# A change to a kernel

A Trainium2 kernel in raw Bass. Each change is traced through the code before it is run; then its result is given, and at the end why.

## The inputs

From the reference program:

~~~python
D_MODEL = 1024
BATCH = 1
SEQ = 512
DEPTH = 2
EPS = 1e-6
HEAD_DIM = 64
Q_BLOCK = 128
LRU_WIDTH = 512
LRU_BLOCKS = 8
LRU_BLOCK = LRU_WIDTH // LRU_BLOCKS
CONV_WIDTH = 4
LRU_C = 8.0
NSA_HEADS = 8
NSA_KV_GROUPS = 2
NSA_HPG = NSA_HEADS // NSA_KV_GROUPS
CMP_LEN = 32
CMP_STRIDE = 16
CMP_HIDDEN = 128
SLC_LEN = 64
SLC_TOPN = 8
WIN = 512
FORCE_SCORE = 1e4
DSA_HEADS = 16
DSA_KV_HEADS = 2
DSA_HPG = DSA_HEADS // DSA_KV_HEADS
IDX_HEADS = 8
IDX_DIM = 64
IDX_TOPK_MAX = 256
D_FF = -(-8 * D_MODEL // (3 * 256)) * 256
NSA_Q = NSA_HEADS * HEAD_DIM
NSA_KV = NSA_KV_GROUPS * HEAD_DIM
IN0_SIZES = (LRU_WIDTH, LRU_WIDTH, NSA_Q, NSA_KV, NSA_KV, NSA_KV, NSA_KV, NSA_KV, NSA_KV, NSA_HEADS * 3)
IN0 = sum(IN0_SIZES)
MIX0 = LRU_WIDTH + NSA_Q
IN1_SIZES = (DSA_HEADS * HEAD_DIM, DSA_KV_HEADS * HEAD_DIM, DSA_KV_HEADS * HEAD_DIM, IDX_HEADS * IDX_DIM, IDX_DIM, IDX_HEADS)
IN1 = sum(IN1_SIZES)
MIX1 = DSA_HEADS * HEAD_DIM
A_WIDTH = D_MODEL // 2
CHUNK = 128
BLOCK = 128
def setup_inputs(seed=0):
    out = dict(first_inputs(seed))
    for name, value in second_inputs(seed + 1).items():
        if name != "x":
            out[name + "_2"] = value
    return out
def setup_inputs(seed=0):
    import zlib
    import numpy as np
    out = dict(_drawn_inputs(seed))
    spreads = {}
    factors = {'l0_norm_mix': 3.32,
     'l0_norm_ffn': 2.95,
     'l0_mod_b': 2.993,
     'l0_conv_b': 4.936,
     'l0_lru_ba': 8.0,
     'l0_lru_bx': 8.0,
     'l0_cmp_pe_k': 7.447,
     'l0_cmp_w1_k': 2.783,
     'l0_cmp_w2_k': 2.684,
     'l1_norm_mix': 3.877,
     'l1_norm_ffn': 2.92,
     'l1_mod_b': 4.042,
     'even_norm_g_2': 3.423,
     'even_b_in_2': 3.221,
     'even_v_ln_g_2': 8.0,
     'even_v_ln_b_2': 8.0,
     'even_b_s_2': 6.364,
     'even_conv_b_2': 3.26,
     'even_conv_ln_g_2': 16.002,
     'even_conv_ln_b_2': 16.433,
     'odd_norm_g_2': 8.0,
     'ffn_norm_g_2': 3.054,
     'ffn_conv_b_2': 3.133,
     'final_norm_g_2': 8.092}
    for name, (base, spread) in spreads.items():
        noise = np.random.default_rng([zlib.crc32(name.encode()), seed]).standard_normal(out[name].shape)
        drawn = base * np.exp(spread * noise) if base else spread * noise
        out[name] = jnp.asarray(drawn.astype(out[name].dtype))
    for name, factor in factors.items():
        out[name] = (out[name] * factor).astype(out[name].dtype)
    return out
~~~

## The kernel

This version passes the check below. Parts that the changes do not touch are left out, as marked.

~~~python
from contextlib import ExitStack
import numpy as np
import concourse.bass as bass
from concourse import mybir
F32 = mybir.dt.float32
F32R = mybir.dt.float32r
ALU = mybir.AluOpType
ACT = mybir.ActivationFunctionType
AX_X = mybir.AxisListType.X
P = 128
D = 1024
T = 512
# ... lines 13 to 23 left out
LC = LRU // P
# ... lines 25 to 28 left out
RING = 4
# ... lines 30 to 32 left out
FFN_PANELS = 2 * FC + KB * len(PARTS)
# ... lines 34 to 36 left out
P_AGATE = P_Q0 + 4
P_KS, P_KW, P_VS, P_VW = range(P_AGATE + LC, P_AGATE + LC + 4)
P_OUT0 = P_VW + 1
P_FFN0 = P_OUT0 + KB
# ... lines 41 to 44 left out
P_Q1 = P_K1 + 1
P_OUT1 = P_Q1 + KB
P_FFN1 = P_OUT1 + KB
P_AG = P_FFN1 + FFN_PANELS
P_V2 = P_AG + 8
P_U = P_V2 + 4
P_OUT2 = P_U + 4
P_TAP = P_AG + 4
TAPS_WITH = {P_TAP + _n: taps for _n, taps in enumerate((2, 2, 2, 2, 2, 4, 2, 4, 4, 2))}
POOL_TAPS = sum(TAPS_WITH.values())
# ... lines 55 to 60 left out
P_OUT3 = P_V3 + KB
P_FFN3 = P_OUT3 + KB
N_PANELS = P_FFN3 + FFN_PANELS
assert P_VS % 2 == 0
# ... lines 65 to 80 left out
for _p in range(MOD_UNTIL):
    _beside_up = _p >= P_FFN0 and (_p - P_FFN0) % (2 * 8 + KB) < 2 * 8
    _last_down = _p >= MOD_UNTIL - KB
    if FIRST_PAIR <= _p < FIRST_PAIR + 8 or _p in (P_OUT0, P_OUT0 + 1, P_OUT0 + 2, P_OUT0 + 4) \
# ... lines 85 to 88 left out
SCORES_AHEAD = 3
PICKED_BEFORE, PICKED_FIRST = 30, 32
COLS = {}
# ... lines 92 to 102 left out
def build(nc, A):
    with ExitStack() as ctx:
# ... lines 105 to 112 left out
        def sem(name):
            return ctx.enter_context(nc.semaphore(name))
        bank = [ctx.enter_context(nc.psum_tensor(f"bank{n}", [P, 512], F32)) for n in range(8)]
# ... lines 116 to 165 left out
        first_mods = [sb(f"first_mods{n}", [P, 4, KB * P], at=at)
                      for n, at in enumerate((hx + 16 * 1024, gx, gx + 16 * 1024, vx))]
# ... lines 168 to 180 left out
        probT = s("probT", [P, 4, T], 16)
# ... lines 182 to 277 left out
        silu_ready = sem("silu_ready")
        cgate_ready = sem("cgate_ready")
        prod_ready = sem("prod_ready")
        f_hi_ready = sem("f_hi_ready")
        f_lo_ready = sem("f_lo_ready")
        score_ready = sem("score_ready")
        masked_ready = sem("masked_ready")
        exp_ready = sem("exp_ready")
# ... lines 286 to 291 stand in the diff
        ot_hi = sem("ot_hi")
        ot_lo = sem("ot_lo")
        spexp = sem("spexp")
        conv_ready = sem("conv_ready")
        lgate_done = sem("lgate_done")
        lsig_ready = sem("lsig_ready")
        ltanh_ready = sem("ltanh_ready")
        lsqrt_ready = sem("lsqrt_ready")
# ... lines 300 to 358 left out
        def taps_beside(p):
            start = 1 + sum(n for q, n in TAPS_WITH.items() if q < p)
# ... lines 361 to 374 left out
        ADD_AT = [SQ_AT[r] - KB * (r > 0) - sum(q < r for q in LAST_BY_PE) for r in range(12)]
# ... lines 376 to 409 left out
        UNITS = (UNITS0, UNITS1, UNITS2)
        N_UNIT = len(UNITS0)
        N_STEP = 4 * KB
        assert all(len(units) == N_UNIT and sum(map(len, units)) == N_STEP for units in UNITS)
        STEP_AT = [[sum(map(len, units[:n])) for n in range(N_UNIT + 1)] for units in UNITS]
        def steps_of(run, n):
            out, off = [], 0
            for step, (i, c, br) in enumerate(UNITS[run][n], STEP_AT[run][n]):
# ... lines 418 to 421 left out
        def masked_count(run, n, w, b):
            at, size = STEP_AT[run][n], len(UNITS[run][n])
            return 2 * (N_STEP * run + at) + b * size + w + 1
# ... lines 425 to 431 left out
            n = P * (i + 1)
            if run == 0:
                return (ksT, kwT)[br - 1][rows_of(b), 0:n]
            return k1[rows_of(b), 0:n] if run == 1 else k3[rows_of(b), c, 0:n]
        def v_of(run, c, br, b, j):
            if run == 0:
                return vtok0[:, j, P * (br - 1) + HD * b:P * (br - 1) + HD * b + HD]
            if run == 1:
# ... lines 440 to 446 stand in the diff
        def out_bank(run, i, c):
            if run == 1 and i == 1:
                return bank[4 + c // 2 % 2]
            return bank[4 + c % 2]
        def out_column(run, i, c):
            return P * (c % 2) if run == 1 and i == 1 else P * i
        ENDED = ({4 + 5 * c: (c,) for c in range(4)},
                 {},
                 {5 * m + n: (2 * m + w,) for m in range(KB // 2) for w, n in enumerate((2, 4))})
# ... lines 456 to 459 left out
        OT_AT = [sum(len(parts) for of in ENDED[:run] for parts in of.values()) for run in range(3)]
# ... lines 461 to 468 left out
        def events_until(run, n):
            return OT_AT[run] + sum(len(parts) for at, parts in ENDED[run].items() if at <= n)
# ... lines 471 to 482 left out
                return out_bank(1, 1, c)[:, 0:2 * P].rearrange("p (c t) -> p c t", c=2)
            return out_bank(1, i, c)[:, P * i:P * i + (2 * P if i == 2 else P)]
        def row_of(n, b, off, w):
            return prob[:, PROB_SLOT[n % PROB_STEPS], b, off:off + w]
        def out_landed(run, k):
            c = k - FIRST_OUT[run]
            last = max(n for n in ENDED[run] if any(part == c or run == 1 and part in ((c, 1), (c - 1, 1)) and part[0] // 2 == c // 2
                                                    for part in ENDED[run][n]))
# ... lines 491 to 504 stand in the diff
                if after is not None:
                    sp_.wait_ge(lo_ready, after)
                sp_.dma_start(raw[:, p % RING if slot is None else slot, :], A["panels"][p])\
                    .then_inc(raw_landed[p % RING if slot is None else slot], 16)
            def load_block(w, b, after=None):
                if after is not None:
                    sp_.wait_ge(mod_summed, after)
                sp_.dma_start(modraw[:, w, :], A["blocks"][b]).then_inc(mod_landed[w], 16)
# ... lines 513 to 529 left out
            n = (N_PANELS - p_first) // 4
# ... lines 531 to 533 left out
            for p in range(p_first + 4 * n, N_PANELS):
                load_raw(p, after=p - RING + 1)
        @block.gpsimd
        def _(pool):
            def split_lo(p, slot):
                pool.wait_ge(hi_ready, p + 1)
                pool.tensor_tensor(w_lo[:, slot, :], raw[:, slot, :], w_hi[:, slot, :].bitcast(F32), ALU.subtract)\
                    .then_inc(lo_ready, 1)
            def split_from(p0, n):
                if n >= RING:
                    with pool.Fori(0, n // RING) as it:
                        for j in range(RING):
                            split_lo(it * RING + (p0 + j), (p0 + j) % RING)
                for p in range(p0 + n // RING * RING, p0 + n):
                    split_lo(p, p % RING)
            def weights(run, n):
                steps = steps_of(run, n)
                pool.wait_ge(factor_ready, N_UNIT * run + n + 1)
                for step, off, i, _, _ in steps:
                    w, u = P * (i + 1), stat_at(run, step, 0)
                    both = prob[:, PROB_SLOT[n % PROB_STEPS], :, off:off + w]
                    m = pool.tensor_tensor(both, both, stat[:, 2, u:u + 2].rearrange("p (b o) -> p b o", o=1)
                                           .broadcast_to((P, 2, w)), ALU.mult)
                m.then_inc(weights_ready, 1)
            def attention(run):
                for n in range(EARLY[run], N_UNIT):
                    weights(run, n)
# ... lines 561 to 563 left out
                pool.wait_ge(y_hi, c + 1)
                of = (2, 3, 0, 1)[c]
                pool.tensor_tensor(h_lo[:, of, :], ya[:, of, :], h_hi[:, of, :].bitcast(F32), ALU.subtract).then_inc(y_lo, 1)
            for n in range(KB // 2):
                pool.wait_ge(squares_ready, 2 * n + 2)
                pool.tensor_tensor(sq0[:, 2 * n, :], sq0[:, 2 * n, :], sq0[:, 2 * n + 1, :], ALU.add).then_inc(two_added, 1)
            split_from(0, 3)
            pool.wait_ge(rb0_ready, 1)
            for k in range(2, KB):
# ... lines 573 to 586 stand in the diff
                    pool.wait_ge(idx_scaled, n + 1)
                    pool.drain()
# ... lines 589 to 595 stand in the diff
            split_from(P_AG, P_TAP + RING - P_AG)
            for p in range(P_TAP + RING, P_OUT2 + RING):
                split_lo(p, p % RING)
                for k in taps_beside(p - RING):
                    pool.wait_ge(tap_made, k)
                    pool.tensor_tensor(cout[:, 1, :], cout[:, 1, :], tapped[:, k % 2, :], ALU.add).then_inc(tap_added, 1)
                    pool.drain()
# ... lines 603 to 610 stand in the diff
                pe.matmul(out, w_h, m_h, start=start, stop=False)
                pe.matmul(out, w_h, m_l, start=False, stop=False)
                return pe.matmul(out, w_l, m_h, start=False, stop=stop)
            def first_block(n):
                pe.wait_ge(first_landed[n], 16)
                if n > 2:
                    pe.wait_ge(mods_ready, n)
                for k in range(KB):
                    m = pe.matmul(FIRST_COLUMN[:, n:n + 1], first_mods[n][:, 0, P * k:P * k + P], csil[:, k:k + 1],
# ... lines 620 to 703 left out
            def column_sums_twice():
                pe.wait_ge(acc_ready, 5)
                for w, of in enumerate((acc, acc2)):
# ... lines 707 to 710 left out
            def ffn(layer, p0, r):
                f, p = FC * layer, p0
                up, down = UP_FROM[layer], DOWN_FROM[layer]
                for n, size in enumerate(PARTS):
# ... lines 715 to 721 left out
                    elif n == 0:
# ... lines 723 to 734 left out
            def attention(run, p_out, last_panels=None):
                at = N_UNIT * run
                def scores(n):
                    if run == 0 and n == 0:
                        pe.wait_ge(bank_free, P_VS)
                        pe.wait_ge(cpt_copied, 2)
                    if run == 1 and n == 0:
                        pe.wait_ge(bank_free, P_Q1 + 1)
                        pe.wait_ge(relu_ready, 2 * len(INDEX))
                    if run == 1 and n == 1:
                        pe.wait_ge(v1t_ready, 1)
                    if n == EVICTED_FOR[run]:
# ... lines 747 to 754 stand in the diff
                                          k_of(run, i, c, br, b), start=True, stop=True)
                            if w == len(UNITS[run][n]) - 1:
# ... lines 757 to 767 stand in the diff
                    if n in BANK_FREE[run]:
                        pe.wait_ge(ot_lo, events_until(run, BANK_FREE[run][n]) if run == 1 else OT_AT[run] + BANK_FREE[run][n])
                    if run == 0 and n % 5 == 0:
                        c = n // 5
                        for b in range(2):
# ... lines 773 to 779 stand in the diff
                            for b in range(2):
                                m = pe.matmul(out[rows_of(b), to:to + P], v_of(run, c, br, b, j),
                                              probT[:, 2 * (n % 2) + b, off + P * j:off + P * j + P],
                                              start=(run > 0 and j == 0), stop=(j == i and (run > 0 or n % 5 == 4)))
                    m.then_inc(pv_done, 1)
                def out_part(p, ks):
                    slot, (m_hi, m_lo) = p % RING, OUT_IN[run]
                    if ks[0] == 0:
                        pe.wait_ge(lo_ready, p + 1)
                        pe.wait_ge(bank_free, p - RING + 1)
                    for k in ks:
                        if k >= FIRST_OUT[run]:
                            pe.wait_ge(ot_lo, out_landed(run, k))
                        m = three(bank[slot][:, :], w_hi[:, slot, P * k:P * k + P], w_lo[:, slot, P * k:P * k + P],
                                  m_hi[:, k, :], m_lo[:, k, :], k == 0, k == KB - 1)
                    if ks[-1] == KB - 1:
                        m.then_inc(panel_done, 1)
                if last_panels is not None:
# ... lines 798 to 809 stand in the diff
                for p in (p_out, p_out + 1):
                    out_part(p, range(KB - 1))
                for p in (p_out, p_out + 1):
                    out_part(p, range(KB - 1, KB))
            pe.wait_ge(csil_ready, 1)
            spread_crow()
            pe.wait_ge(filled, 1)
            for n in range(KB // 2):
# ... lines 818 to 876 left out
            for p in range(3, P_VS):
# ... lines 878 to 883 left out
                elif p == 5:
                    pe.wait_ge(lsig_ready, 2)
                    gate_products()
                elif p == 6:
                    pe.wait_ge(gate_sig, 1)
                    hidden(1)
                elif p == 7:
                    pe.wait_ge(hid_ready, 2)
                    lru_gates(1)
                elif p == 8:
                    pe.wait_ge(lsig_ready, 4)
                    hidden_and_gates_turned()
                elif p == 9:
                    pe.wait_ge(hid_copied, 1)
                    second_layer()
                elif p == 10:
# ... lines 900 to 902 left out
                elif p == 11:
                    pe.wait_ge(cs_added, 1)
                    lru_gates(2)
                elif p == 12:
                    pe.wait_ge(lsig_ready, 6)
                    lru_gates(3)
                elif p == 14:
# ... lines 910 to 912 left out
            def last_panels(beside):
                token_panels(P_VS, beside)
            attention(0, P_OUT0, last_panels)
            for p in range(P_OUT0 + 2, P_OUT0 + KB):
# ... lines 917 to 923 left out
            def index_scores(m):
# ... lines 925 to 927 left out
                elif m >= 2:
# ... lines 929 to 963 left out
            for p in range(P_Q1, P_OUT1 - 1):
                panel(p, p % RING, h_hi, h_lo)
                for m in INDEX_BESIDE[p - P_Q1]:
                    index_scores(m)
                if p == P_OUT1 - 2:
                    values_turned()
            def last_panels(beside):
                beside(0)
                panel(P_OUT1 - 1, (P_OUT1 - 1) % RING, h_hi, h_lo)
            attention(1, P_OUT1, last_panels)
            panels(P_OUT1 + 2, KB - 2, h_hi, h_lo)
            rstd(3)
            ffn(1, P_FFN1, 3)
            for k_range in (range(KB - 1), range(KB - 1, KB)):
                for p in (P_AG, P_AG + 1):
# ... lines 979 to 1001 left out
            k_blocks(P_AG + 2, range(4), False)
            spread(4, bank[5], QB)
            spread(5, bank[6], 5 * QB)
            k_blocks(P_AG + 2, range(4, KB), False)
            panels(P_AG + 3, 5, h_hi, h_lo)
# ... lines 1007 to 1063 left out
            for p in range(P_Q3, P_V3):
# ... lines 1065 to 1067 left out
                elif p == P_Q3 + 1:
                    spread(8, bank[6], QB)
            token_panels(P_V3)
            for p in range(P_V3 + 2, P_OUT3 - 2, 2):
                token_panels(p)
            def last_panels(beside):
                token_panels(P_OUT3 - 2, beside)
            pe.wait_ge(rot_done, 2 * KB)
            attention(2, P_OUT3, last_panels)
            panels(P_OUT3 + 2, KB - 2, g_hi, g_lo)
# ... lines 1078 to 1080 left out
        def _(act):
            def split_hi(p, slot=None, landed=None):
                if isinstance(p, int):
                    if p >= N_PANELS:
                        return
                    slot, landed = p % RING, 16 * (p // RING + 1)
                act.wait_ge(raw_landed[slot], landed)
                if not isinstance(p, int) or p >= RING:
                    act.wait_ge(panel_done, p - RING + 1)
                act.activation(w_hi[:, slot, :], raw[:, slot, :], ACT.Copy).then_inc(hi_ready, 1)
            def split_hi_loop(it, p):
                split_hi(it * 4 + p, p % RING, it * 16 + 16 * (p // RING + 1))
# ... lines 1093 to 1108 left out
            def first_high():
                for k in range(KB):
                    if k == 4:
                        split_hi(3)
# ... lines 1113 to 1123 left out
                    elif k >= 2:
# ... lines 1125 to 1127 left out
            def project(p0, r):
                for n in range(KB):
                    if n < KB - 1:
                        split_hi(p0 + n + RING)
                    act.wait_ge(bank_free, p0 + n + 1)
                    square(r, n, x[:, n, :])
                split_hi(p0 + KB - 1 + RING)
            def project_folded(p0, r):
                for n in range(KB):
                    act.wait_ge(bank_free, p0 + n + 1)
                    act.activation(FOLD_IN[r][0][:, n, :], x[:, n, :], ACT.Copy, scale=gain(r, n)).then_inc(h_hi_ready, 1)
# ... lines 1139 to 1143 left out
                    split_hi(p0 + n + RING)
            def ffn(layer, p0, r):
                f, p = FC * layer, p0
                for part, size in enumerate(PARTS):
                    with act.Fori(0, size // 2) as it:
                        for a in range(2):
# ... lines 1150 to 1159 left out
                            act.activation(DOWN_FROM[layer][0][:, it * 2 + a, :], prod[:, a, :], ACT.Copy).then_inc(f_hi_ready, 1)
# ... lines 1161 to 1167 left out
                    elif layer in (0, 3):
# ... lines 1169 to 1172 left out
            def exponentials(run, n):
                for b in range(2):
                    for w, (step, off, i, _, _) in enumerate(steps_of(run, n)):
                        u, row = stat_at(run, step, b), row_of(n, b, off, P * (i + 1))
                        act.wait_ge(masked_ready, masked_count(run, n, w, b))
                        act.activation(row, row, ACT.Exp, bias=stat[:, 0, u:u + 1], scale=-1.0,
                                       accum_out=stat[:, 1, u:u + 1]).then_inc(exp_ready, 1)
            def attention(run):
                at = N_UNIT * run
                def copy_even(n):
# ... lines 1183 to 1192 stand in the diff
                    act.activation(h_hi[:, of, :], ya[:, of, :], ACT.Copy).then_inc(y_hi, 1)
                def out_high(n):
                    for part in ended(run, n):
# ... lines 1196 to 1214 stand in the diff
            act.activation(csil[:, :], cols[:, COLS["c"]:COLS["c"] + KB], ACT.Silu).then_inc(csil_ready, 1)
            act.wait_ge(filled, 2)
            act.activation(sp[:, 1, :], sp[:, 0, :], ACT.Exp, scale=-1.0).then_inc(spexp, 1)
            act.wait_ge(x_landed, 16)
            for n in range(KB):
                act.activation(sq0[:, n, :], x[:, n, :], ACT.Square).then_inc(squares_ready, 1)
            act.activation(root[:, 6 * QB - 1:6 * QB], one, ACT.Sqrt)
            for p in range(3):
                split_hi(p)
# ... lines 1224 to 1235 left out
            def copy_out(p):
# ... lines 1237 to 1241 left out
                elif p < P_KS:
# ... lines 1243 to 1245 left out
                act.activation(out, bank[p % RING][:, :], ACT.Copy).then_inc(bank_free, 1)
# ... lines 1247 to 1266 left out
            for p in range(P_OUT0):
                if p == 2:
                    act.wait_ge(small_landed, 16)
                    act.activation(wg_hi[:, :, :], w_small[:, :, :], ACT.Copy).then_inc(gate_split, 1)
                elif p == 3:
                    for half in range(2):
                        m = act.activation(crow[:, T * half:T * half + T], CROW[half][:, :], ACT.Copy)
                    m.then_inc(crow_ready, 1)
                elif p == 4:
                    hidden_gelu(0)
                elif p == 5:
                    lru_sigmoids(0)
                elif p == 6:
                    act.wait_ge(gate_done, 1)
                    act.activation(gT[0:24, :], bank[5][0:24, :], ACT.Sigmoid).then_inc(gate_sig, 1)
                elif p == 7:
                    hidden_gelu(1)
                    act.dma_start(mask[:, :, :], A["causal"]).then_inc(masks_landed, 16)
                elif p == 8:
                    lru_sigmoids(1)
                elif p == 9:
                    lru_decays((0, 1))
                elif p == 12:
# ... lines 1290 to 1292 left out
                elif p == 13:
                    lru_sigmoids(3)
                elif p == 14:
                    lru_decays((2, 3))
                elif p == 15:
                    act.wait_ge(cpt_done, 1)
                    for half in range(2):
                        act.activation(cpT[:, half, :, :], bank[4 + half][:, :].rearrange("p (i t) -> p i t", i=QB), ACT.Copy)\
                            .then_inc(cpt_copied, 1)
                    act.wait_ge(bank_free, P_AGATE + LC)
                    for c in range(LC):
                        act.activation(ya[:, c, :], ya[:, c, :], ACT.Gelu_apprx_tanh).then_inc(agelu_ready, 1)
                if P_Q0 <= p < P_VS:
# ... lines 1306 to 1314 stand in the diff
            take_root(1)
            h_high(1)
            ffn(0, P_FFN0, 1)
            take_root(2)
            h_high(2)
            for p in range(P_QI, P_KI):
                split_hi(p + RING)
            act.wait_ge(panel_done, P_KI + 1)
            act.activation(wiT[HD:P, :], bank[P_KI % RING][HD:P, :], ACT.Copy).then_inc(ki_ready, 1)
            split_hi(P_KI + RING)
            split_hi(P_V1 + RING)
            def index_relu(n):
# ... lines 1327 to 1331 left out
                elif n >= 4:
                    act.wait_ge(idx_pool_added, n - IDX_HEADS - 3)
                act.activation(row, bank[4 + n % 4][:, 0:P * (i + 1)], ACT.Relu, scale=IDX_SCALE).then_inc(relu_ready, 1)
                if n >= IDX_HEADS:
                    act.drain()
                    act.activation(row, row, ACT.Copy, scale=small[:, i, hh:hh + 1]).then_inc(idx_scaled, 1)
            for n in range(IDX_HEADS):
                index_relu(n)
            split_hi(P_K1 + RING)
            for p in range(P_Q1, P_OUT1):
                if p == P_OUT1 - 1:
                    exponentials(1, 0)
                act.wait_ge(panel_done, p + 1)
# ... lines 1345 to 1352 stand in the diff
                        .then_inc(v1t_ready, 1)
                for m in INDEX_BESIDE[p - P_Q1]:
                    index_relu(2 * m)
                    index_relu(2 * m + 1)
            attention(1)
            act.dma_start(wsT[:, :, :], A["wsT"]).then_inc(layer2_landed, 16)
            act.dma_start(rows[:, :, :], A["rows"]).then_inc(layer2_landed, 16)
            act.dma_start(bs[:, :, :], A["bs"]).then_inc(layer2_landed, 16)
            project(P_OUT1, 3)
# ... lines 1362 to 1369 left out
            act.activation(rb4[:, :], bank[5][:, :], ACT.Copy).then_inc(rb4_ready, 1)
            def make_taps(p):
                for k in taps_beside(p):
# ... lines 1373 to 1376 left out
                    act.activation(tapped[:, k % 2, :], pad[:, 1, k:k + T], ACT.Copy, scale=col("cconv", 4 * k + 1))\
                        .then_inc(tap_made, 1)
            for c in range(4):
                split_hi(P_AG + 2 * c + RING)
                make_taps(P_AG + 2 * c)
                p = P_AG + 2 * c + 1
# ... lines 1383 to 1387 left out
                split_hi(p + RING)
                make_taps(p)
                if c == 1:
                    for k in range(PE_TAPS):
                        m = act.activation(diag(k), ident[:, :], ACT.Copy, scale=col("cconv", 4 * k + 3))
                    m.then_inc(diag_ready, 1)
            for p in range(P_V2, P_U):
                split_hi(p + RING)
# ... lines 1396 to 1402 left out
            act.activation(cout[:, 3, :], bank[PE_TAP_BANK][:, :], ACT.Copy).then_inc(chunk3_ready, 1)
            make_taps(P_U - 1)
            for c in range(4):
                split_hi(P_U + c + RING)
# ... lines 1407 to 1410 left out
            for c in range(4):
                act.wait_ge(y_ready, LC + c + 1)
                act.activation(h_hi[:, c, :], ysp[:, c % 2, :], ACT.Copy).then_inc(y_hi, 1)
# ... lines 1414 to 1429 left out
            for p in range(P_Q3, P_V3):
# ... lines 1431 to 1436 left out
                for half in range(4):
                    of = half ^ 1
                    m = act.activation(rot[32 * half:32 * half + 32, n % 2, :], bank[p % RING][32 * of:32 * of + 32, :],
                                       ACT.Copy)
                m.then_inc(rot_copied, 1)
                if n == 0:
                    take_root(8)
                split_hi(p + RING)
            for p in range(P_V3, P_OUT3):
# ... lines 1446 to 1453 stand in the diff
            ffn(3, P_FFN3, 9)
            take_root(10)
            for k in range(KB):
                act.wait_ge(yout_ready, k + 1)
                act.dma_start(A["out"][k], yout[:, k, :]).then_inc(yout_stored, 16)
            act.wait_ge(yout_stored, 16 * KB)
        @block.vector
        def _(dve):
# ... lines 1462 to 1591 left out
            def ffn(layer, p0, r):
# ... lines 1593 to 1598 left out
                for part, size in enumerate(PARTS):
# ... lines 1600 to 1633 left out
                    elif layer in (0, 3):
# ... lines 1635 to 1638 left out
            def masked(run, n, b):
                dve.wait_ge(score_ready, 2 * (N_UNIT * run + n) + b + 1)
                if n >= PROB_STEPS:
                    dve.wait_ge(pt_done, 2 * (N_UNIT * run + n - PROB_STEPS) + 2)
                for step, off, i, _, _ in steps_of(run, n):
                    w, u = P * (i + 1), stat_at(run, step, b)
                    dve.tensor_tensor_reduce(row_of(n, b, off, w), score_bank(run, n, b)[:, off:off + w], mask[:, i, 0:w],
                                             -SCALE, HIGHEST, ADD, ALU.min, stat[:, 0, u:u + 1])\
                        .then_inc(masked_ready, 1)
            def invert(run, n):
                steps = steps_of(run, n)
                u = stat_at(run, steps[0][0], 0)
                dve.wait_ge(exp_ready, masked_count(run, n, len(steps) - 1, 1))
                m = dve.reciprocal(stat[:, 2, u:u + 2 * len(steps)], stat[:, 1, u:u + 2 * len(steps)])
                if run == 0:
                    dve.drain()
                    for step, _, i, c, br in steps:
                        u = stat_at(run, step, 0)
                        gate = small[:, i, :].rearrange("p (b c n) -> p c n b", b=2, n=3)[:, c, br, :]
                        m = dve.tensor_tensor(stat[:, 2, u:u + 2], stat[:, 2, u:u + 2], gate, MUL)
                m.then_inc(factor_ready, 1)
            def attention(run, beside=None, times=0):
                at = N_UNIT * run
                until = 2 * KB - 1
                def copy_odd(n):
# ... lines 1664 to 1670 stand in the diff
                        dve.wait_ge(ot_hi, events_until(run, n))
# ... lines 1672 to 1699 stand in the diff
                own = COLS[("g0mix", "g0ffn", "g1mix", "g1ffn")[r]]
                dve.scalar_tensor_tensor(out=gains[:, KB * r:KB * r + KB], in0=modv[:, at:at + KB], scalar=1.0,
                                         in1=cols[:, own:own + KB], op0=ADD, op1=MUL)
                dve.drain()
            def sum_rows(n, ws):
                dve.wait_ge(first_landed[n], 16)
                for w in ws:
                    for half in range(2):
# ... lines 1708 to 1765 left out
            def first_mod(n):
                dve.drain()
                biased, own = COLS["modb"], COLS["g0mix"]
                for w, at in enumerate((2 * n, 2 * n + 1, KB + 2 * n, KB + 2 * n + 1)):
# ... lines 1770 to 1776 left out
                for k in (2 * n, 2 * n + 1):
                    m = dve.tensor_scalar(gains[:, k:k + 1], modv[:, KB + k:KB + k + 1], 1.0, cols[:, own + k:own + k + 1], ADD, MUL)
# ... lines 1779 to 1898 left out
            for p in range(P_OUT0):
# ... lines 1900 to 1905 left out
                elif p == 2:
                    dve.wait_ge(gate_split, 1)
                    dve.tensor_tensor(wg_lo[:, :, :], w_small[:, :, :], wg_hi[:, :, :].bitcast(F32), SUB).then_inc(gate_split, 1)
                elif p == 9:
                    turned_copies()
                elif p == 10:
                    diagonals()
                elif p == 11:
                    compressed_max()
                elif p == 13:
                    compressed_factors()
                if p == FIRST_PAIR:
                    dve.wait_ge(crow_ready, 1)
                sum_mods(p)
                if P_AX <= p < P_Q0:
                    copy_out(p, axp[:, p - P_AX, TAPS_LRU - 1:])
# ... lines 1922 to 1931 stand in the diff
                if p == 3:
                    dve.memset(kdiag[:, :], 0.0)
                    dve.memset(vdiag[:, :, :], 0.0)
                elif p == 10:
                    lru_scan(0)
                elif p == 12:
                    lru_scan(1)
                elif p == 14:
                    lru_scan(2)
                elif p == 15:
                    lru_scan(3)
                elif p == 16:
                    dve.wait_ge(masks_landed, 16)
                    masked(0, 0, 0)
                    masked(0, 0, 1)
# ... lines 1947 to 1949 left out
            project(0, P_OUT0, 1)
# ... lines 1951 to 1999 left out
            for b in range(2):
                masked(1, 0, b)
# ... lines 2002 to 2004 left out
            invert(1, 0)
# ... lines 2006 to 2009 left out
            project(1, P_OUT1, 3)
# ... lines 2011 to 2051 left out
            for c in range(4):
                p = P_AG + 2 * c
# ... lines 2054 to 2181 left out
            for p in range(P_V3 + 2, P_OUT3, 2):
                if p == P_OUT3 - 2:
                    for n in range(EARLY[2]):
                        for b in range(2):
                            masked(2, n, b)
                    invert(2, 0)
                    invert(2, 1)
                copy_tokens(p, v3t, P * (p - P_V3), root[:, QB:2 * QB])
            attention(2)
            project_folded(3, P_OUT3, 9)
# ... lines 2192 to 2206 left out
    g, u, out, at = panel_arrays(wg), panel_arrays(wu), [], 0
# ... lines 2208 to 2212 left out
def laid_out(a):
# ... lines 2214 to 2239 left out
    assert out["panels"].shape[0] == N_PANELS
# ... lines 2241 to 2243 left out
    batches = [np.stack([by_row[b] if n < 2 or w else mods[b] for w, b in enumerate(of)]) for n, of in enumerate(first_of)]
# ... lines 2245 to 2273 left out
    for b in range(2):
        for w_, name in enumerate(("l0_lru_wa", "l0_lru_wx")):
# ... lines 2276 to 2312 left out
~~~

## The check

Each version is built for the chip and then run in the instruction-level simulator with its race detector on. The run must end, and the outputs must be finite and agree with the reference within bounds. A version can fail by a data race, a semaphore race, a deadlock, NaN or inf, wrong values, a read of memory that it has not written, or a refusal by the build. The simulator fills memory that was never written with NaN and refuses most reads of bytes that still belong to an earlier tile. The race detector takes semaphore waits and drains, with what follows from them, as order. Queue order serves between TensorE's matmuls and transposes, except in the row-tile case below; on another engine it does not order a compute instruction's write after an earlier compute instruction's read, whatever the distance. It also counts as data races, when nothing orders them, two engines on one PSUM bank and 32-partition quadrant, reads included; two matmuls from different row tiles of one tiling mode into one bank and quadrant; and two Pool instructions in which different Q7 cores both read or both write the same 16 partitions, the cores being counted from each operand's start partition. A wait on an engine's compute instruction covers its earlier compute instructions. Most reads of SBUF or PSUM bytes last written under another tensor's name are refused, padding included.

## Change 1, to the kernel above

~~~diff
--- before.py
+++ after.py
@@ -286,6 +286,7 @@
         pt_done = sem("pt_done")
         pt_even = sem("pt_even")
         pt_odd = sem("pt_odd")
+        pt_odd_scalar = sem("pt_odd_scalar")
         pv_done = sem("pv_done")
         factor_ready = sem("factor_ready")
         weights_ready = sem("weights_ready")
@@ -440,7 +441,7 @@
                 return v1t[:, j, HD * b:HD * b + HD]
             at = HD * (2 * c + b)
             return v3t[:, j, at:at + HD]
-        EARLY = (2, 1, 2)
+        EARLY = (1, 1, 2)
         INDEX = [(i, c) for i in reversed(range(1, QB)) for c in range(IDX_HEADS // 2)]
         INDEX_BESIDE = ((4,), (5, 6), (7,), (8, 9), (10,), (11,), (), ())
         FIRST_OUT = (4, 0, 0)
@@ -491,14 +492,22 @@
             return events_until(run, last)
         def odd_by_scalar(run, n):
             return run == 0 and n % 4 == 0 or run == 1 and n < N_UNIT // 2
-        SCORE_BANKS = ((6, 7, 0, 1),) * 3
-        EVICTED_FOR = (3, 2, 3)
-        SPLIT_BESIDE = ({10: P_OUT0 + 2, 13: P_OUT0 + 3}, {12: P_OUT1 + 3}, {10: P_OUT3 + 2, 13: P_OUT3 + 3})
+        BANK_PAIRS = ((6, 7), (0, 1), (2, 3))
+        EVICTED_FOR = (2, 2, 3)
         PROB_SLOT = (0, 2, 3, 1)
         def score_bank(run, n, b):
-            own = SCORE_BANKS[run]
-            fixed = max(EARLY[run], 1)
-            return bank[4 + b] if n < fixed else bank[own[(2 * (n - fixed) + b) % len(own)]]
+            if n < EARLY[run]:
+                return bank[4 + b]
+            turn_of_use = n - 2 if n <= 4 else 2 * n - 5 - (n + 1) % 2
+            return bank[BANK_PAIRS[(turn_of_use + 2 - EARLY[run]) % 3][b]]
+        def odd_copied(run, n):
+            by = odd_by_scalar(run, n)
+            count = sum(odd_by_scalar(r, m) == by for r in range(run + 1) for m in range(n + 1 if r == run else N_UNIT))
+            return pt_odd_scalar if by else pt_odd, count
+        def turn_bank(run, n, b):
+            return bank[BANK_PAIRS[(2 * n + 3 - n % 2 + 2 - EARLY[run]) % 3][b]]
+        def masked_until(run, n):
+            return 2 * (N_STEP * run + STEP_AT[run][n + 1])
         @block.sync
         def _(sp_):
             def load_raw(p, slot=None, after=None):
@@ -573,14 +582,13 @@
                 pool.tensor_tensor(sq0[:, k, :], x[:, k, :], rb0[:, :], ALU.mult).then_inc(xr_pool_ready, 1)
             split_from(3, P_OUT0 - 1)
             weights(0, 0)
-            weights(0, 1)
+            split_from(P_OUT0 + 2, 2)
             attention(0)
-            split_from(P_OUT0 + 2, P_Q1 - P_OUT0 + 2)
+            split_from(P_OUT0 + RING, P_Q1 - P_OUT0)
             for p in range(P_Q1, P_OUT1):
                 if p == P_OUT1 - 1:
                     weights(1, 0)
-                else:
-                    split_lo(p + RING, (p + RING) % RING)
+                split_lo(p + RING, (p + RING) % RING)
                 for n in [2 * m + b - IDX_HEADS for m in INDEX_BESIDE[p - P_Q1] for b in range(2)]:
                     i, hh = INDEX[(n + IDX_HEADS) // 2][0], n % IDX_HEADS
                     score = iacc[:, i - 1, 0:P * (i + 1)]
@@ -589,7 +597,7 @@
                     pool.tensor_tensor(score, irel[:, n % 4, 0:P * (i + 1)],
                                        mask[:, i, 0:P * (i + 1)] if hh == 0 else score, ALU.add).then_inc(idx_pool_added, 1)
             attention(1)
-            split_from(P_OUT1 + 3, P_AG - P_OUT1 - 3)
+            split_from(P_OUT1 + RING, P_AG - P_OUT1 - RING)
             pool.wait_ge(layer2_landed, 48)
             pool.affine_select(out=wsT[:, :, :], in_=wsT[:, :, :], compare_op=ALU.is_ge, fill=0.0, base=0,
                                pattern=[[0, 8], [1, P]], channel_multiplier=-1).then_inc(ws_masked, 1)
@@ -603,8 +611,9 @@
             split_from(P_OUT2 + RING, P_OUT3 + 2 - P_OUT2 - RING)
             weights(2, 0)
             weights(2, 1)
+            split_from(P_OUT3 + 2, 2)
             attention(2)
-            split_from(P_OUT3 + 2, N_PANELS - P_OUT3 - 2)
+            split_from(P_OUT3 + RING, N_PANELS - P_OUT3 - RING)
         @block.tensor
         def _(pe):
             def three(out, w_h, w_l, m_h, m_l, start, stop):
@@ -747,8 +756,13 @@
                         pe.wait_ge(bank_free, p_out)
                     if 0 < n < EARLY[run]:
                         pe.wait_ge(masked_ready, masked_count(run, n, 0, 0) - 1)
-                    elif n > max(EARLY[run], 1):
-                        pe.wait_ge(masked_ready, masked_count(run, n - 1, 0, 0) - 1)
+                    elif n == 4:
+                        pe.wait_ge(masked_ready, masked_until(run, 1))
+                    elif n > 4 and n % 2:
+                        pe.wait_ge(masked_ready, masked_until(run, n - 1))
+                    elif n > 4:
+                        pe.wait_ge(pt_even, at + n - 5)
+                        pe.wait_ge(*odd_copied(run, n - 6))
                     for w, (_, off, i, c, br) in enumerate(steps_of(run, n)):
                         for b in range(2):
                             m = pe.matmul(score_bank(run, n, b)[:, off:off + P * (i + 1)], q_of(run, i, c, b),
@@ -757,11 +771,14 @@
                                 m.then_inc(score_ready, 1)
                 def turn(n):
                     pe.wait_ge(weights_ready, at + n + 1)
-                    for b, copied in enumerate((pt_even, pt_odd)):
-                        if n:
-                            pe.wait_ge(copied, at + n)
+                    if n == 0 or n % 2 and n + 2 < N_UNIT:
+                        pe.wait_ge(masked_ready, masked_until(run, n + 2))
+                    if n and n % 2 == 0:
+                        pe.wait_ge(pt_even, at + n)
+                        pe.wait_ge(*odd_copied(run, n - 1))
+                    for b in range(2):
                         for j in range(QB):
-                            m = pe.transpose(bank[2 + b][:, P * j:P * j + P],
+                            m = pe.transpose(turn_bank(run, n, b)[:, P * j:P * j + P],
                                              prob[:, PROB_SLOT[n % PROB_STEPS], b, P * j:P * j + P], ident[:, :])
                         m.then_inc(pt_done, 1)
                 def values(n):
@@ -773,7 +790,7 @@
                             pe.matmul(out_bank(0, 0, c)[rows_of(b), :].rearrange("p (i t) -> p i t", i=QB),
                                       vdiag[:, 2 * (c % 2) + b, :], cpT[:, c // 2, :, :], start=True, stop=False)
                     pe.wait_ge(pt_even, at + n + 1)
-                    pe.wait_ge(pt_odd, at + n + 1)
+                    pe.wait_ge(*odd_copied(run, n))
                     for _, off, i, c, br in steps_of(run, n):
                         out, to = out_bank(run, i, c), out_column(run, i, c)
                         for j in range(i + 1):
@@ -798,12 +815,16 @@
                     last_panels(lambda j: scores(j // 2) if j in range(0, 2 * EARLY[run], 2) else None)
                 for n in range(EARLY[run], SCORES_AHEAD):
                     scores(n)
-                for n in range(N_UNIT):
-                    if n + SCORES_AHEAD < N_UNIT:
-                        scores(n + SCORES_AHEAD)
+                for n in range(0, N_UNIT, 2):
+                    for ahead in (n + SCORES_AHEAD, n + SCORES_AHEAD + 1):
+                        if ahead < N_UNIT:
+                            scores(ahead)
                     turn(n)
+                    turn(n + 1)
                     if n:
+                        values(n - 2)
                         values(n - 1)
+                values(N_UNIT - 2)
                 values(N_UNIT - 1)
                 if run == 0:
                     pe.wait_ge(y_lo, LC)
@@ -1183,10 +1204,10 @@
                     act.wait_ge(pt_done, 2 * (at + n) + 1)
                     if n >= 2:
                         act.wait_ge(pv_done, at + n - 1)
-                    act.activation(probT[:, 2 * (n % 2), :], bank[2][:, :], ACT.Copy).then_inc(pt_even, 1)
+                    act.activation(probT[:, 2 * (n % 2), :], turn_bank(run, n, 0)[:, :], ACT.Copy).then_inc(pt_even, 1)
                     if odd_by_scalar(run, n):
                         act.wait_ge(pt_done, 2 * (at + n) + 2)
-                        act.activation(probT[:, 2 * (n % 2) + 1, :], bank[3][:, :], ACT.Copy).then_inc(pt_odd, 1)
+                        act.activation(probT[:, 2 * (n % 2) + 1, :], turn_bank(run, n, 1)[:, :], ACT.Copy).then_inc(pt_odd_scalar, 1)
                 def recurrence_high(c):
                     act.wait_ge(y_ready, c + 1)
                     of = (2, 3, 0, 1)[c]
@@ -1196,19 +1217,21 @@
                         act.wait_ge(pv_done, at + n + 1)
                         act.activation(out_part_of(run, part, OUT_IN[run][0]), bank_part_of(run, part), ACT.Copy)\
                             .then_inc(ot_hi, 1)
-                for n in range(N_UNIT):
-                    if n >= SCORES_AHEAD:
-                        copy_even(n - SCORES_AHEAD)
-                    if n >= EARLY[run]:
-                        exponentials(run, n)
-                    if n in SPLIT_BESIDE[run]:
-                        split_hi(SPLIT_BESIDE[run][n])
+                def unit(n):
+                    exponentials(run, n)
                     if run == 0 and n in (4, 5, 6, 7):
                         recurrence_high(n - 4)
-                    out_high(n - SCORES_AHEAD - 1)
-                for n in range(N_UNIT - SCORES_AHEAD, N_UNIT):
+                for n in range(EARLY[run], SCORES_AHEAD):
+                    unit(n)
+                for n in range(0, N_UNIT, 2):
+                    for ahead in (n + SCORES_AHEAD, n + SCORES_AHEAD + 1):
+                        if ahead < N_UNIT:
+                            unit(ahead)
                     copy_even(n)
+                    copy_even(n + 1)
+                    out_high(n - 2)
                     out_high(n - 1)
+                out_high(N_UNIT - 2)
                 out_high(N_UNIT - 1)
             act.dma_start(ident[:, :], A["ident"]).then_inc(consts_landed, 16)
             act.wait_ge(consts_landed, 32)
@@ -1306,9 +1329,7 @@
                     copy_out(p)
                 if p == P_VS:
                     exponentials(0, 0)
-                    exponentials(0, 1)
-                if p < P_VS:
-                    split_hi(p + RING)
+                split_hi(p + RING)
             act.wait_ge(panel_done, P_OUT0)
             attention(0)
             project(P_OUT0, 1)
@@ -1345,8 +1366,7 @@
                 if p == P_Q1:
                     act.wait_ge(bank_free, P_Q1)
                 act.activation(q1[:, p - P_Q1, :], bank[p % RING][:, :], ACT.Copy).then_inc(bank_free, 1)
-                if p < P_OUT1 - 1:
-                    split_hi(p + RING)
+                split_hi(p + RING)
                 if p == P_OUT1 - 2:
                     act.wait_ge(v1_turned, 1)
                     act.activation(v1t[:, :, :], bank[6][:, :].rearrange("p (j n) -> p j n", j=QB), ACT.Copy)\
@@ -1446,8 +1466,7 @@
                 if p == P_OUT3 - 2:
                     exponentials(2, 0)
                     exponentials(2, 1)
-                if p < P_OUT3 - 2:
-                    split_hi(p + RING)
+                split_hi(p + RING)
             attention(2)
             project_folded(P_OUT3, 9)
             take_root(9)
@@ -1664,7 +1683,7 @@
                     dve.wait_ge(pt_done, 2 * (at + n) + 2)
                     if n >= 2:
                         dve.wait_ge(pv_done, at + n - 1)
-                    dve.tensor_copy(probT[:, 2 * (n % 2) + 1, :], bank[3][:, :]).then_inc(pt_odd, 1)
+                    dve.tensor_copy(probT[:, 2 * (n % 2) + 1, :], turn_bank(run, n, 1)[:, :]).then_inc(pt_odd, 1)
                 def out_low(n):
                     to_hi, to_lo = OUT_IN[run]
                     if ended(run, n):
@@ -1672,28 +1691,33 @@
                     for part in ended(run, n):
                         dve.tensor_tensor(out_part_of(run, part, to_lo), bank_part_of(run, part),
                                           out_part_of(run, part, to_hi).bitcast(F32), SUB).then_inc(ot_lo, 1)
-                early = EARLY[run]
-                for n in range(N_UNIT):
-                    if n >= early:
-                        masked(run, n, 0)
-                    if n >= SCORES_AHEAD and not odd_by_scalar(run, n - SCORES_AHEAD):
-                        copy_odd(n - SCORES_AHEAD)
-                    if n >= early:
-                        masked(run, n, 1)
-                    if n > early:
-                        invert(run, n - 1)
-                    out_low(n - SCORES_AHEAD - 2)
+                def unit(n):
+                    for b in range(2):
+                        masked(run, n, b)
                     if run == 1 and n < until:
                         more = max(n - 1, 0) * times // (until - 2) - max(n - 2, 0) * times // (until - 2)
                         for _ in range(more):
                             beside()
-                invert(run, N_UNIT - 1)
-                for n in range(N_UNIT - SCORES_AHEAD, N_UNIT):
-                    if not odd_by_scalar(run, n):
-                        copy_odd(n)
-                    out_low(n - 2)
-                out_low(N_UNIT - 2)
-                out_low(N_UNIT - 1)
+                for n in range(EARLY[run], SCORES_AHEAD):
+                    unit(n)
+                    if n > EARLY[run]:
+                        invert(run, n - 1)
+                for n in range(0, N_UNIT, 2):
+                    if n + 2 < N_UNIT:
+                        invert(run, n + 2)
+                    if n + 3 < N_UNIT:
+                        unit(n + 3)
+                    out_low(n - 4)
+                    out_low(n - 3)
+                    if n + 4 < N_UNIT:
+                        unit(n + 4)
+                    if n + 3 < N_UNIT:
+                        invert(run, n + 3)
+                    for turned in (n, n + 1):
+                        if not odd_by_scalar(run, turned):
+                            copy_odd(turned)
+                for n in range(N_UNIT - 4, N_UNIT):
+                    out_low(n)
                 dve.drain()
             def set_gains(r):
                 at = (r // 2) * MOD + (1 if r % 2 == 0 else 4) * KB
@@ -1922,10 +1946,7 @@
                     lru_conv(p - P_AX)
                 elif p == P_VW:
                     invert(0, 0)
-                    masked(0, 1, 0)
-                    masked(0, 1, 1)
                     recurrence_gated(0)
-                    invert(0, 1)
                     recurrence_gated(1)
                     dve.wait_ge(bank_free, P_VS)
                     copy_tokens(P_VS, vtok0, 0)
~~~

### Trace

1. The hunks, in order.
- A semaphore `pt_odd_scalar` is added.
- `EARLY` becomes (1, 1, 2).
- `SCORE_BANKS` and `SPLIT_BESIDE` go. `score_bank` and `turn_bank` now rotate pairs (6,7), (0,1), (2,3). `EVICTED_FOR` is (2, 2, 3). `odd_copied` and `masked_until` are new.
- Pool: the two panels after `p_out+1` are split before each attention; `weights(0, 1)` moves inside.
- PE: new waits in `scores` and `turn`; units go in pairs.
- ACT and DVE: odd copies use two semaphores, loops go by pairs, and `split_hi(p + RING)` is unconditional in three loops.
- DVE at `P_VW`: `masked(0,1)` and `invert(0,1)` leave.

2. Bank uses, before the shift `2 - EARLY`. Scores: s1=-1, s2=0, s3=1, s4=2, s5=5, s6=6, s7=9, s8=10. Turns: t0=3, t1=4, t2=7, t3=8, t4=11, t5=12. PE issues s1..s4, t0, t1, s5, s6, t2, t3, s7, s8, which is this order. Each use therefore inherits the pair from the use three earlier.
- s4 follows s1: `masked_until(run, 1)`.
- t0 follows s2 and t1 follows s3: `masked_until(run, n + 2)`.
- s5 follows s4: `masked_until(run, n - 1)`.
- s6 follows t0: `pt_even` at `at+1`, and `odd_copied(run, 0)`.
- t2 follows t1: `pt_even` at `at+2`, and `odd_copied(run, 1)`.
- t3 follows s5: `masked_until(5)`.
- s7 follows s6, and s8 follows t2 by `pt_even` 3 and `odd_copied(2)`.
Each wait names exactly the reader of the inherited bank.

3. The last trips, with 20 units (`ENDED` reaches 4+5·3=19). s18=30 follows t12=27 and s19=33 follows s18. t16=35 follows t15=32, t17=36 follows s19, and t18=39 follows t17. t19=40 has no wait of its own, since `n + 2 < N_UNIT` is false. Uses 37 and 34 would be s21 and s20, which do not exist, so the predecessor is t14=31. `values(14)`, in trip 16, waited for `pt_even` of 14 and `odd_copied(run, 14)`. This closes.

4. Entry to the banks. With EARLY 1: s1 on 6,7; s2 on 0,1; s3 on 2,3. With EARLY 2: s2 on 6,7; s3 on 0,1; s4 on 2,3. `EVICTED_FOR` is 2 and 3 respectively, so `bank_free >= p_out` stands before the first use of banks 0..3. In run 0, s1 now lacks the old wait on unit 0's `masked_ready`. Could bank 6 or 7 still be being read? s0 waits `bank_free` P_VS and `cpt_copied` 2; ACT sets the latter at p == 15, after the sigmoids at 13. DVE's printed steps at p = 14 and 15 are `lru_scan` calls. Some users of 6 and 7 stand in left-out lines, so this rests partly on them; no printed line shows a conflict. In run 1 s1 was on 6,7 already and waits `v1t_ready`.

5. Exit: do `out_part` writes into banks 0..3 meet an unfinished copy? `values(18)` and `values(19)` wait for their even and odd copies; s19 was awaited by t17. All last uses of 0..3 are covered before `out_part`.

6. Semaphore counts. `odd_by_scalar` for run 0 is n%4 == 0 (5 units), run 1 n < 10 (10), run 2 none. ACT alone increments `pt_odd_scalar`, DVE alone `pt_odd`. `odd_copied(1, 9)` gives 5+10=15, the 15th scalar copy. `odd_copied(1, 10)` gives 15+1=16 on `pt_odd`, DVE's 16th. No wait can be met by the other engine. A wait on n-1 need not cover n-2, but only n-1's bank is taken there.

7. Deadlock in trip n. `scores(n+3)` needs masked n+2, made in DVE's trip n-2. `scores(n+4)` needs copies n-2, made in trip n-2. `turn(n)` needs `invert(n)` and copy n-1, both from trip n-2. `turn(n+1)` needs `invert(n+1)` from trip n-2, and masked n+3, which DVE does before unit n+4. Unit n+4 waits for `pt_done` of n (four slots), which is before `turn(n+1)`. ACT's unit n+4 waits on that mask, then copies n and n+1. Copies n and n+1 need `pv_done` of `values(n-2)` and `values(n-1)`, which PE issues after both turns without needing these copies. First trip: the prelude gives `invert(1)` after unit 2 in runs 0 and 1; run 2 has inverts 0 and 1 beforehand. Final trip 16 gives unit 19, `invert(18)` and `invert(19)`. No cycle.

8. Output banks: can `values` wait for an `out_low` now too late? In run 2, c=2 starts at unit 5 and needs c=0, ended at unit 2. `values(5)` is in PE trip 6; `out_low(2)` is in DVE trip 6, before `unit(n + 4)`, and its `out_high(2)` was in ACT trip 4. With the next head in the other bank, unit 7 waits for unit 4: both trip 8. For u to u+2 in general: even u has both in trip u+4, odd u both in u+3. Only a distance of one could cycle. Run 0 has unit 10 after unit 4. Run 1's `ENDED` entries and the `BANK_FREE` table are left out, so run 1 is not closed by count; distance two and above holds.

9. `probT`: `copy_even(n)` and `copy_odd(n)` wait `pv_done` at `at + n - 1`, which is `values(n-2)`, the prior reader of that half. Closed. `prob` reuse waits `pt_done` of n-4. Closed.

10. Splits. ACT's unconditional `split_hi(p + RING)` runs to P_OUT0+3, P_OUT1+3 and P_OUT3+3, and `project` resumes at `p0 + RING`. Pool's runs end at the same panels: old end P_OUT0+2+P_Q1-P_OUT0+2 = P_Q1+4, new P_OUT0+4+P_Q1-P_OUT0, equal. Could Pool's wait before `attention(0)` stall? `split_hi(P_OUT0+3)` needs `panel_done >= P_OUT0`; the token panels precede `scores(1)` and need neither these splits nor `weights(0,1)`. `w_lo` is overwritten only after `hi_ready`, which follows that `panel_done`. Raw panel P_OUT0+3 needs `lo_ready` P_OUT0, already supplied. Closed.

11. `vtok0` is written by DVE, while unit 0's copies are ACT's. `turn(0)` waits for masked unit 2, which DVE runs after `copy_tokens`. Closed. In run 1, `beside()` still follows the same unit's masks, with the same `more`, so the mask order holds.

12. Legality. PSUM is touched only by PE, ACT and DVE. Even and odd turn copies read different banks, as the Trainium skill's PSUM page demands for two engines. Transposes overwrite whole banks already drained, and score matmuls keep `start=True` on disjoint columns.

13. No fault is met. The riskiest new access is `turn(n)` overwriting a score bank, closed by `pe.wait_ge(masked_ready, masked_until(run, n + 2))`. The remaining doubts are run 1's left-out `BANK_FREE` and earlier readers of banks 6 and 7. The forecast is a pass.

Verdict before the run: it passes the check (chance of passing: 82 in 100).

### Result

The version passed the check.

## Why change 1 passed

A near version failed with a semaphore race:

~~~text
SemaphoreRace: PE (I-1798) waits for semaphore $161 pt_odd >= 1, which can be met by Activation (I-10935) (incremented it to 1) and also by DVE (I-14032) (incremented it to 2): on hardware the wait may pass after either.
~~~

From that version to this one (the hunks that bear on the fault; 4 others are left out):

~~~diff
--- before.py
+++ after.py
@@ -287,4 +287,5 @@
         pt_even = sem("pt_even")
         pt_odd = sem("pt_odd")
+        pt_odd_scalar = sem("pt_odd_scalar")
         pv_done = sem("pv_done")
         factor_ready = sem("factor_ready")
@@ -758,5 +763,5 @@
                     elif n > 4:
                         pe.wait_ge(pt_even, at + n - 5)
-                        pe.wait_ge(pt_odd, at + n - 5)
+                        pe.wait_ge(*odd_copied(run, n - 6))
                     for w, (_, off, i, c, br) in enumerate(steps_of(run, n)):
                         for b in range(2):
~~~

The tight place is the pair of odd copies left in flight together. PE now issues `turn(n)` and `turn(n + 1)` before any wait on their copies. In run 0 `odd_by_scalar` gives the copy of unit 0 to ACT and that of unit 1 to DVE, with no order between them.

The near version let both raise `pt_odd`. Its message names a PE wait for `pt_odd >= 1` that either engine's increment can meet. That is likely `pe.wait_ge(pt_odd, at + n - 5)` in `scores(6)`, the first such wait in program order. DVE's increment alone could have let PE pass before ACT's copy. The rule comes from the message: an increment that could meet a wait in place of one that the wait counts must be ordered after the wait or after the increments that the wait counts.

Here ACT's odd copies raise only `pt_odd_scalar`, DVE's raise `pt_odd`, and `return pt_odd_scalar if by else pt_odd, count` counts one engine's copies: `odd_copied(0, 0)` is 1 on ACT's, `odd_copied(0, 1)` 1 on DVE's.

The old kernel shared `pt_odd` safely: `pe.wait_ge(copied, at + n)` stood before the transposes of unit n, whose `pt_done` the next copy needed, so the increments came in turn.

Bank reuse holds too: each pair's next user waits for its last reader, or, as `turn(19)` behind `values(14)`, follows a PE wait that did.

The trace in hindsight. The forecast was right. Step 6 decided it: each odd semaphore has one incrementing engine, and the recounts hold (5+10=15; 15+1=16). It did not say that two copies in flight are what makes sharing unsafe, nor why the old sharing was safe.

Two statements were too wide, without harm to the forecast. Step 2's "s4 follows s1" holds in runs 0 and 1 alone: in run 2 `EARLY` is 2, so s1 is on banks 4 and 5, s4 is the first user of banks 2 and 3, and its wait for `masked_until(run, 1)` names no reader of them. Step 7 calls trip 16 final, though with 20 units the loops end with trip 18, which makes no unit.

Step 4 rested on left-out users of banks 6 and 7. Step 8 rested on the unprinted `BANK_FREE` and on inferred unit starts, and left run 1's distances open. Step 7's four slots rest on `PROB_STEPS`, which is not printed; `PROB_SLOT` has four entries. The pass settles both open doubts for the simulator: no conflict at entry and no cycle over the output banks. A run on a chip was not run.

To carry over. When a loop is regrouped so that two copies by different engines can be in flight together, check whether they raise one semaphore: sharing was safe here because the consumer's wait stood between them, and it is unsafe when a wait counts only one of the two increments and neither that wait nor anything else orders them. Give each engine its own count and recompute every threshold per engine.
